# A change to a kernel

A Trainium2 kernel in Tile. Each change is traced through the code before it is run; then its result is given, and at the end why.

## The inputs

From the reference program:

~~~python
D_MODEL = 1024
BATCH = 1
SEQ = 512
DEPTH = 2
N_MIXERS = 4
GROUP_WIDTH = D_MODEL // N_MIXERS
HEAD_DIM = 64
FOX_HEADS = GROUP_WIDTH // HEAD_DIM
RET_HEADS = GROUP_WIDTH // HEAD_DIM
POOL_WINDOWS = (2, 4, 8, 16)
POOL_GROUPS = len(POOL_WINDOWS)
POOL_GROUP_DIM = GROUP_WIDTH // POOL_GROUPS
CONV_WIDTH = 31
CONV_CH = GROUP_WIDTH
N_IN = 3 * GROUP_WIDTH + FOX_HEADS + GROUP_WIDTH + 4 * GROUP_WIDTH + 2 * CONV_CH
D_FF = ((8 * D_MODEL + 3 * 256 - 1) // (3 * 256)) * 256
Q_BLOCK = 128
RET_CHUNK = 128
ROPE_BASE = 10000.0
EPS = 1e-6
kernel_name = "hymba_style_fox_pool_retnet_conformer_trunk"
_drawn_inputs = setup_inputs
def setup_inputs(seed: int = 0) -> dict:
    key = jax.random.key(seed)
    ks = jax.random.split(key, 24)
    f32 = jnp.float32
    D, G = D_MODEL, GROUP_WIDTH
    nrm = lambda k, shape, s: jax.random.normal(k, shape, f32) * s
    return {
        "x": jax.random.normal(ks[0], (BATCH, SEQ, D), f32),
        "c": jax.random.normal(ks[1], (BATCH, D), f32),
        "positions": jnp.broadcast_to(jnp.arange(SEQ, dtype=jnp.int32)[None, :], (BATCH, SEQ)),
        "ada_w": nrm(ks[2], (DEPTH, D, 6 * D), 0.5 * D ** -0.5),
        "ada_b": nrm(ks[3], (DEPTH, 6 * D), 0.01),
        "norm_mix_g": 1.0 + nrm(ks[4], (DEPTH, D), 0.1),
        "norm_ffn_g": 1.0 + nrm(ks[5], (DEPTH, D), 0.1),
        "w_in": nrm(ks[6], (DEPTH, D, N_IN), D ** -0.5),
        "fox_fb": jax.random.uniform(ks[7], (DEPTH, FOX_HEADS), f32, 2.0, 5.0),
        "pool_w": nrm(ks[8], (DEPTH, POOL_GROUPS, POOL_GROUP_DIM, POOL_GROUP_DIM), POOL_GROUP_DIM ** -0.5),
        "pool_scale": 1.0 + nrm(ks[9], (DEPTH, G), 0.1),
        "ret_gn_g": 1.0 + nrm(ks[10], (DEPTH, G), 0.1),
        "conv_w": nrm(ks[11], (DEPTH, CONV_WIDTH, CONV_CH), CONV_WIDTH ** -0.5),
        "conv_b": nrm(ks[12], (DEPTH, CONV_CH), 0.01),
        "conv_ln_g": 1.0 + nrm(ks[13], (DEPTH, CONV_CH), 0.1),
        "conv_ln_b": nrm(ks[14], (DEPTH, CONV_CH), 0.01),
        "w_out": nrm(ks[15], (DEPTH, D, D), D ** -0.5),
        "ffn_w1": nrm(ks[16], (DEPTH, D, D_FF), D ** -0.5),
        "ffn_w3": nrm(ks[17], (DEPTH, D, D_FF), D ** -0.5),
        "ffn_w2": nrm(ks[18], (DEPTH, D_FF, D), D_FF ** -0.5),
        "final_g": 1.0 + nrm(ks[19], (D,), 0.1),
    }
def setup_inputs(seed=0):
    import zlib
    import numpy as np
    out = dict(_drawn_inputs(seed))
    spreads = {}
    factors = {'ada_b': 3.514,
     'pool_scale': 2.87,
     'ret_gn_g': 3.87,
     'conv_b': 8.0,
     'conv_ln_g': 3.671,
     'conv_ln_b': 46.052,
     'fox_fb': 24.328}
    for name, (base, spread) in spreads.items():
        noise = np.random.default_rng([zlib.crc32(name.encode()), seed]).standard_normal(out[name].shape)
        drawn = base * np.exp(spread * noise) if base else spread * noise
        out[name] = __import__('jax').numpy.asarray(drawn.astype(out[name].dtype))
    for name, factor in factors.items():
        out[name] = (out[name] * factor).astype(out[name].dtype)
    return out
~~~

## The kernel

This version passes the check below. Parts that the changes do not touch are left out, as marked.

~~~python
import math
from contextlib import ExitStack
import concourse.bass as bass
import concourse.tile as tile
from concourse import mybir
from concourse._compat import with_exitstack
from concourse.masks import make_identity
F32 = mybir.dt.float32
F32R = mybir.dt.float32r
I32 = mybir.dt.int32
AF = mybir.ActivationFunctionType
# ... lines 12 to 17 stand in the diff
D = 1024
KD = D // P
DEPTH = 2
N_IN = 2564
D_FF = 2816
CONV_W = 31
PAD = CONV_W - 1
EPS = 1e-6
BIG = 1e30
COL = dict(fq=0, fk=256, fv=512, pu=772, rq=1028, rk=1284, rv=1540, rg=1796, cu=2052)
# ... lines 28 to 34 stand in the diff
BUFS = dict(pw=2, ada=KN["bada"], ared=2, qk=4, acs=KN["bacs"], v=2, ff1=1, ff2=1, ff3=1, ff4=1, cumD=2, P=KN["bP"], rP=KN["brP"], PT=KN["bPT"], mx=KN["bmx"], cb=1,
            vs=1, t=KN["bt"], pl=KN["bpl"], rx=KN["brx"], hp=2, hc=2, st=2, r8=KN["br8"])
C_U, C_BIG, C_RC, C_DM, C_XI, C_COL, C_PM = 0, 128, 256, 288, 800, 1056, 1068
N_CST = C_PM + (P if KN["RD"] == "pe" else 0)
@with_exitstack
def trunk(ctx, tc, x, c, positions, ada_w, ada_b, norm_mix_g, norm_ffn_g, w_in, fox_fb,
# ... lines 41 to 47 stand in the diff
    ps = ctx.enter_context(tc.tile_pool(name="ps", bufs=1, space=PSUM))
    dr = ctx.enter_context(tc.tile_pool(name="dr", bufs=2, space=bass.MemoryType.DRAM))
    uid = [0]
    def nm(s):
        uid[0] += 1
        return f"{s}_{uid[0]}"
    def const(shape, name, dt=F32):
        return cp.tile(list(shape), dt, tag=name, name=name)
    def tmp(tag, w=None):
        full = dict(pw=P, ared=32, mx=8, vs=16, ff1=16, ff2=16, ff3=16, ff4=16, t=S, pl=TW, hp=PAD + S, v=1040,
                    st=64, r8=16).get(tag, S)
        t_ = tp.tile([P, full], F32, tag=tag, name=nm(tag), bufs=BUFS[tag])
        return t_[:, 0:full if w is None else w]
    def bank():
        return ps.tile([P, S], F32, tag="mm", name=nm("mm"), bufs=KN["MM"])
    def small():
        return ps.tile([P, S], F32, tag="sm", name=nm("sm"), bufs=KN["SM"])
# ... lines 65 to 70 left out
    def tri(ap, n):
        return ap.rearrange("p (a n) -> p a n", n=n)
# ... lines 73 to 77 left out
    ident = const([P, P], "ident")
    make_identity(nc, ident)
    ones = const([P, P], "ones")
    G.memset(ones, 1.0)
    sel = const([P, 32], "sel")
    hones = const([P, 2], "hones")
    G.memset(hones, 0.0)
    for hh in range(2):
# ... lines 86 to 99 left out
    yh = [const([P, S], f"yh{k}", F32R) for k in range(KD)]
    yl = [const([P, S], f"yl{k}", F32R) for k in range(KD)]
# ... lines 102 to 104 left out
    cact = const([P, KD], "cact")
# ... lines 106 to 109 left out
    for name, _, n in VB:
        voff[name] = rows
        rows += n
    nvec = rows
    vecT = const([P, nvec], "vecT")
    vecH = const([P, nvec], "vecH")
# ... lines 116 to 120 left out
        raw = wp.tile([P, PIECE], F32, tag="raw", name=nm("raw"), bufs=NR)
        return tri(raw[:, 0:nk * nn], nn)
    def fetch_w(src, nk, nn):
        raw = raw_tile(nk, nn)
# ... lines 125 to 132 left out
        h = wp.tile([P, PIECE], F32R, tag="wh", name=nm("wh"), bufs=NW)
# ... lines 134 to 136 left out
        lo = wp.tile([P, PIECE], F32R, tag="wl", name=nm("wl"), bufs=NW)
        V.tensor_tensor(out=lo[:, 0:n], in0=raw, in1=f(h[:, 0:n]), op=ALU.subtract)
# ... lines 139 to 149 left out
    for l in range(DEPTH):
# ... lines 151 to 160 left out
        outs = 0
# ... lines 162 to 176 left out
    tiles = []
# ... lines 178 to 190 left out
    def start_bg(name, g, front=False):
        running.insert(0 if front else len(running), [name, 0.0, g])
        return g
    def step(e):
        try:
            next(e[2])
        except StopIteration:
            running.remove(e)
    def slot(w=1.0):
        for e in list(running):
            e[1] += RATE[cur["layer"]][e[0]] * w * cur["on"]
            while e[1] >= 1.0 and e in running:
                e[1] -= 1.0
                step(e)
    def finish_bg(gens):
        for g in gens:
            for e in [e for e in running if e[2] is g]:
# ... lines 208 to 216 stand in the diff
        PE.matmul(o, ll, rh, start=False, stop=stop)
    FULL = ((0, S),)
    HALF = ((0, H2), (H2, S))
    def group(n, th, tl, nk, cols, done):
        ws = [take() for _ in range(n)]
        banks = banks4()[:n]
        for (a, b) in cols:
# ... lines 224 to 230 stand in the diff
                done(i, banks[i], a, b)
                if b == S:
                    rel()
                slot(2.0 * (b - a) / S)
    def one(th, tl, nk):
        h, lo = take()
        b = bank()
        for k in range(nk):
            if k == 4:
                slot()
            mm3(b, h[:, k], lo[:, k], th[k], tl[k], k == 0, k == nk - 1)
        rel()
        return b
    def token_major(n, done):
        ws = [take() for _ in range(2)]
# ... lines 246 to 255 left out
    def ada_set(l, j, n, pt):
        V.tensor_tensor(out=mod[l][:, j:j + n], in0=pt, in1=adbT[:, l * 48 + j:l * 48 + j + n], op=ALU.add)
    def ada_add(acc, r, kk):
        ck = cact[:, kk:kk + 1]
        if kk == 0:
            V.tensor_scalar(out=acc, in0=r, scalar1=ck, scalar2=None, op0=ALU.mult)
        else:
            V.scalar_tensor_tensor(out=acc, in0=r, scalar=ck, in1=acc, op0=ALU.mult, op1=ALU.add)
# ... lines 264 to 266 left out
    def aux_cols(n):
        aux_at[0] += n
        return aux[:, aux_at[0] - n:aux_at[0]]
    def first_acc(w):
        ring = ["acs"] * KN["bacs"] + ["P"] * KN["bP"] + ["rP"] * KN["brP"] + ["qk"] * 4
        accn[0] += 1
        return tmp(ring[accn[0] % len(ring)], w)
    def first_load(j, n):
        kk = 4 // n
        rs = []
        for k0 in range(0, KD, kk):
            s_ = slotn[0] % 16
            slotn[0] += 1
            r = tp.tile([P, S], F32, tag=("ah", "al")[s_ % 2] + str(s_ // 2), name=nm("ad"), bufs=1)
            r = tri(r, n * P)
# ... lines 282 to 322 stand in the diff
                PE.matmul(pt[32 * q:32 * q + 32, 0:KD], sel, tri(red, 4)[:, :, q], start=True, stop=True)
            ada_set(l, part * KD, KD, pt[:, 0:KD])
            yield
    def make_gs(l, i, k0=0, n=KD):
        o = (8 if i == 0 else 32) + k0
        g = vaT[:, l * 8 + k0:l * 8 + k0 + n] if i == 0 else vecT[:, voff["nf"] + l * 8 + k0:voff["nf"] + l * 8 + k0 + n]
        V.scalar_tensor_tensor(out=gs[l][i][:, k0:k0 + n], in0=mod[l][:, o:o + n], scalar=1.0, in1=g,
                               op0=ALU.add, op1=ALU.mult)
    def token_sums(src, n):
        pt = aux_cols(n)
        for t in range(n):
            PE.matmul(pt[:, t:t + 1], src[:, t * P:(t + 1) * P], ones[:, 0:1], start=True, stop=True)
        return pt
    def rsqrt(out_, ms):
        G.tensor_tensor(out=out_, in0=ms, in1=mhalf[:, 0:ms.shape[-1]], op=ALU.pow)
    def token_rsqrt(pt, n, scale, eng="V"):
        r = tmp("r8")
        if eng == "A":
            A.activation(r[:, 0:n], pt[:, 0:n], AF.Identity, bias=eps, scale=scale)
        else:
            V.tensor_scalar(out=r[:, 0:n], in0=pt[:, 0:n], scalar1=scale, scalar2=EPS, op0=ALU.mult, op1=ALU.add)
        rsqrt(r[:, 8:8 + n], r[:, 0:n])
        return r[:, 8:8 + n]
    def spread(r, n):
        pb = small()
        for t in range(n):
            PE.matmul(pb[:, t * P:(t + 1) * P], r[:, t:t + 1].to_broadcast([P, P]), ident, start=True, stop=True)
        return pb
    def mod_t(l, i, k, u, v, rs):
        y = tmp("t", v - u)
        V.scalar_tensor_tensor(out=y, in0=xT[:, k, u:v], scalar=gs[l][i][:, k:k + 1], in1=rs,
                               op0=ALU.mult, op1=ALU.mult)
# ... lines 355 to 360 left out
    def mod_lo(l, i, k, u, v, y):
        sh = shift(l, i, k)
        V.scalar_tensor_tensor(out=yl[k][:, u:v], in0=y, scalar=sh, in1=f(yh[k][:, u:v]), op0=ALU.add, op1=ALU.subtract)
# ... lines 364 to 367 left out
    class Norm:
        def __init__(self, l, i):
            self.l, self.i, self.acc, self.cnt = l, i, {}, {}
        def chunk(self, k, a, b):
            for (u, v) in HALF:
                if u < a or v > b:
                    continue
                n = self.cnt.get(u, 0)
                if n == 0:
                    self.acc[u] = tmp("P", H2)
                    A.activation(self.acc[u], xT[:, k, u:v], AF.Square)
                else:
                    sq = tmp("PT", H2)
                    A.activation(sq, xT[:, k, u:v], AF.Square)
# ... lines 382 to 390 stand in the diff
        return (tp.tile([P, S], F32R, tag=f"ah{k}", name=nm("ah"), bufs=1),
                tp.tile([P, S], F32R, tag=f"al{k}", name=nm("al"), bufs=1))
    def split(pair, src):
        A.copy(pair[0], src)
        V.tensor_tensor(out=pair[1], in0=src, in1=f(pair[0]), op=ALU.subtract)
    xn, ssq = [], const([P, 4], "ssq0")
    def load_x(t):
        xt = wp.tile([P, PIECE], F32, tag="wh", name=nm("xn"), bufs=NW)[:, 0:D]
        nc.sync.dma_start(xt, x[0, t * P:(t + 1) * P, :])
        xn.append(xt)
    def use_x(t):
        for hf in range(2):
            pt = small()
            for j in range(4):
                PE.transpose(pt[:, j * P:(j + 1) * P], xn[t][:, (hf * 4 + j) * P:(hf * 4 + j + 1) * P], ident)
            (V.tensor_copy if hf else A.copy)(xT[:, hf * 4:hf * 4 + 4, t * P:(t + 1) * P], tri(pt, P))
        junk = wp.tile([P, PIECE], F32, tag="wl", name=nm("xq"), bufs=NW)[:, 0:D]
# ... lines 408 to 419 left out
    pt = small()
# ... lines 421 to 430 left out
    pt = small()
# ... lines 432 to 438 left out
    OF = KN["OF"]
# ... lines 440 to 443 left out
    def first_tasks(si, part):
# ... lines 445 to 452 left out
        at = task("l" + c, k0, load)
        def one(k):
            rk, ck, w = st["r"][k], cact[:, k:k + 1], who[k]
# ... lines 456 to 482 left out
        at = task("p" + c, k0, group, 0.0, (at,))
# ... lines 484 to 496 left out
        at = task("lw" + q, k, load)
        at = task("wh" + q, k, hi, 0.0, (at,))
        return st, task("wl" + q, k, lo, 0.0, (at,))
    def chunk_tasks(k):
# ... lines 501 to 504 left out
        at = task("t", k, tt, 0.0, (put_c[k],))
        at = task("yh", k, lambda: mod_hi(0, 0, k, 0, S, st["t"]), 0.0, (at, put_h[k]))
        at = ready[k] = task("yl", k, lambda: mod_lo(0, 0, k, 0, S, st["t"]), 0.0, (at,))
# ... lines 508 to 513 left out
        if k % 4 == 3:
            wq, atw = weight_tasks(k + k // 4 + 1, k, "q")
            def prodq(i, q):
                h, lo = wq["w"]
                if len(fqb) <= i:
                    fqb.append(small())
                kk = k - 3 + q
                mm3(fqb[i], h[:, q, i * P:(i + 1) * P], lo[:, q, i * P:(i + 1) * P], yh[kk], yl[kk], kk == 0, kk == KD - 1)
            for q in range(4):
                for i in range(2):
                    last[4 + i] = task("mq", k, lambda i=i, q=q: prodq(i, q), (q * 2 + i) * OF["dq"],
# ... lines 525 to 527 left out
        put_c += first_tasks(si, 1)
        put_h += first_tasks(si, 0)
    for k in range(KD):
        chunk_tasks(k)
    tasks.sort(key=lambda e: e[:2])
    with (tc.manual_schedule(engines={dict(V=V, A=A, G=G, P=PE, S=nc.sync)[e].engine for e in KN["MS"]})
# ... lines 534 to 539 stand in the diff
    V.tensor_reduce(out=sel, in_=ident.rearrange("p (a n) -> p n a", n=32), axis=AX.X, op=ALU.add)
    def after(t_, k=KN["GK"], at=0):
# ... lines 542 to 571 stand in the diff
        pi = tp.tile([P, S], I32, tag="rx", name=nm("pi"), bufs=BUFS["rx"])
        after(pi.bitcast(F32))
        nc.sync.dma_start(pi, positions.to_broadcast([P, S]))
        ang = tmp("rx")
        kk = cos_t
        V.tensor_copy(ang, pi)
        V.tensor_scalar(out=ang, in0=ang, scalar1=inv_c, scalar2=None, op0=ALU.mult)
        M = 12582912.0
        V.tensor_scalar(out=kk, in0=ang, scalar1=1.0 / (2 * math.pi), scalar2=M, op0=ALU.mult, op1=ALU.add)
        V.tensor_scalar(out=kk, in0=kk, scalar1=-M, scalar2=None, op0=ALU.add)
        yield
        c1 = 6.28125
        c2 = 0.0019350051879882812
        c3 = 2 * math.pi - c1 - c2
        for cc in (c1, c2, c3):
            V.scalar_tensor_tensor(out=ang, in0=kk, scalar=-cc, in1=ang, op0=ALU.mult, op1=ALU.add)
        lim = 3.1415925
        V.tensor_scalar(out=ang, in0=ang, scalar1=lim, scalar2=-lim, op0=ALU.min, op1=ALU.max)
        yield
        A.activation(sin_t, ang, AF.Sin)
        if KN["RD"] != "pe":
            V.tensor_scalar(out=sin_t, in0=sin_t, scalar1=sgn_c, scalar2=None, op0=ALU.mult)
        V.scalar_tensor_tensor(out=ang, in0=ang, scalar=-1.0, in1=ang, op0=ALU.mult, op1=ALU.max)
        A.activation(cos_t, ang, AF.Sin, bias=hpi, scale=-1.0)
        yield
    mix = [None] * 8
    def held(k):
        return tp.tile([P, S], F32, tag=k, name=nm(k), bufs=1)
    def conv_glu(ab, gb):
        hp = tmp("hp", PAD + S)
        G.memset(hp[:, 0:PAD], 0.0)
        sg = tmp("t")
        A.activation(sg, gb, AF.Tanh, scale=0.5)
        V.scalar_tensor_tensor(out=hp[:, PAD:], in0=sg, scalar=1.0, in1=ab, op0=ALU.add, op1=ALU.mult)
        return hp
    def conv_gen(l, hps):
        hcs = [tmp("hc") for _ in range(2)]
        for j in range(2):
            A.activation(hcs[j], hps[j][:, 0:S], AF.Identity, scale=cwT[:, l, j, 0:1], bias=col("cb", l * 2 + j))
        for t in range(1, CONV_W):
            for j in range(2):
                V.scalar_tensor_tensor(out=hcs[j], in0=hps[j][:, t:t + S], scalar=cwT[:, l, j, t:t + 1],
                                       in1=hcs[j], op0=ALU.mult, op1=ALU.add)
            yield
        yield
        pm = small()
        for j in range(2):
            PE.matmul(pm, ones, hcs[j], start=j == 0, stop=j == 1)
        for j in range(2):
            V.scalar_tensor_tensor(out=hcs[j], in0=pm, scalar=-1.0 / 256, in1=hcs[j], op0=ALU.mult, op1=ALU.add)
        sqs = [tmp("t") for _ in range(2)]
        for j in range(2):
# ... lines 624 to 630 stand in the diff
            V.tensor_tensor(out=hcs[j], in0=hcs[j], in1=rs, op=ALU.mult)
            A.activation(hcs[j], hcs[j], AF.Identity, scale=hcol("clg", l * 2 + j), bias=hcol("clb", l * 2 + j))
            A.activation(sqs[j], hcs[j], AF.Tanh)
            V.scalar_tensor_tensor(out=hcs[j], in0=sqs[j], scalar=1.0, in1=hcs[j], op0=ALU.add, op1=ALU.mult)
            mix[6 + j] = act_pair(6 + j)
            split(mix[6 + j], hcs[j])
        yield
    def log_forget(l, ff):
        z = tmp("ff1")
        V.tensor_tensor(out=tri(z, 4), in0=ff, in1=fb[:, l:l + 1, :].to_broadcast([P, 4, 4]), op=ALU.add)
        t1 = tmp("ff2")
        V.scalar_tensor_tensor(out=t1, in0=z, scalar=-1.0, in1=z, op0=ALU.mult, op1=ALU.min)
        A.activation(t1, t1, AF.Exp)
        w = tmp("ff3")
        V.tensor_scalar(out=w, in0=t1, scalar1=1.0, scalar2=None, op0=ALU.add)
        d = tmp("ff4")
        V.scalar_tensor_tensor(out=d, in0=w, scalar=-1.0, in1=t1, op0=ALU.add, op1=ALU.subtract)
        A.activation(w, w, AF.Ln)
        V.tensor_tensor(out=w, in0=d, in1=w, op=ALU.subtract)
        V.scalar_tensor_tensor(out=z, in0=z, scalar=0.0, in1=w, op0=ALU.min, op1=ALU.add)
        return tri(z, 4)
    def fox_gen(l, q, k, v):
# ... lines 653 to 672 stand in the diff
            cds[h] = cd
        def scores(pair, i):
            w = (i + 1) * P
            sts = [small(), small()]
            for hh in range(2):
                r0 = 64 * hh
                PE.matmul(sts[hh][:, 0:w], q[pair][r0:r0 + 64, i * P:w], k[pair][r0:r0 + 64, 0:w], start=True, stop=True)
            for hh in range(2):
                h, st = 2 * pair + hh, sts[hh]
                cb, cd = cbs[h], cds[h]
                pr = tmp("P")
                mx = tmp("mx")
                V.tensor_tensor_reduce(out=pr[:, i * P:w], in0=st[:, i * P:w], in1=cd[:, i * P:w], scale=1.0,
                                       scalar=3e38, op0=ALU.add, op1=ALU.min, accum_out=mx[:, 0:1])
                m = mx[:, 0:1]
                if i > 0:
                    V.tensor_tensor_reduce(out=pr[:, 0:i * P], in0=st[:, 0:i * P], in1=cb[:, 0:i * P], scale=1.0,
                                           scalar=3e38, op0=ALU.add, op1=ALU.min, accum_out=mx[:, 1:2])
                    m = mx[:, 2:3]
                    V.scalar_tensor_tensor(out=m, in0=mx[:, 0:1], scalar=mx[:, 1:2], in1=mx[:, 0:1],
                                           op0=ALU.min, op1=ALU.min)
                A.activation(pr[:, 0:w], pr[:, 0:w], AF.Exp, bias=m, scale=-1.0, accum_out=mx[:, 4:5])
                V.reciprocal(mx[:, 5:6], mx[:, 4:5])
                V.tensor_scalar(out=pr[:, 0:w], in0=pr[:, 0:w], scalar1=mx[:, 5:6], scalar2=None, op0=ALU.mult)
                prob[h, i] = pr
        def turn(pair, i):
            w = (i + 1) * P
            for h in (2 * pair, 2 * pair + 1):
                pr = prob.pop((h, i))
                tt = small()
                for j in range(i + 1):
                    PE.transpose(tt[:, j * P:(j + 1) * P], pr[:, j * P:(j + 1) * P], ident)
                prT[h, i] = tmp("PT")
# ... lines 706 to 724 stand in the diff
            if s_ >= 2:
                weigh(*todo[s_ - 2])
            if s_ < n:
                scores(*todo[s_])
            yield
            if 0 <= s_ - 1 < n:
                turn(*todo[s_ - 1])
            if s_ == 3:
                decay(2)
                decay(3)
            yield
    def rope(l, xs, o, scale):
        sw = tmp("rx")
        if KN["RD"] == "pe":
            pt = small()
            PE.matmul(pt, cs[:, C_PM:C_PM + P], xs, start=True, stop=True)
        else:
            pt = sw
            for a in range(4):
                getattr(nc, KN["RD"]).dma_start(sw[32 * a:32 * a + 32, :], xs[32 * (a ^ 1):32 * (a ^ 1) + 32, :])
        V.tensor_tensor(out=o, in0=xs, in1=cos_t, op=ALU.mult)
        V.tensor_tensor(out=sw, in0=pt, in1=sin_t, op=ALU.mult)
        V.tensor_tensor(out=o, in0=o, in1=sw, op=ALU.add)
# ... lines 748 to 754 stand in the diff
        for n in range(4):
            PE.transpose(kt[:, n * P:(n + 1) * P], k[:, n * P:(n + 1) * P], ident)
        km = tmp("rP")
        for hh in range(2):
            A.activation(tri(km, P)[:, :, hh * 64:(hh + 1) * 64], tri(kt, P)[:, :, hh * 64:(hh + 1) * 64],
                         AF.Identity, scale=ccol(4 + 2 * pair + hh))
        sts = [small(), small()]
        for n in range(4):
            for hh in range(2):
                r0 = 64 * hh
                PE.matmul(sts[hh][:, n * P:(n + 1) * P], k[r0:r0 + 64, n * P:(n + 1) * P],
                          q[r0:r0 + 64, n * P:(n + 1) * P], start=True, stop=True)
        prs = []
        for hh in range(2):
            h = 2 * pair + hh
            pr = tmp("rP")
# ... lines 771 to 784 left out
        for n in range(3):
            s_ = tp.tile([P, 64], F32, tag="st", name=nm("st"), bufs=6)
            if n == 0:
                V.tensor_copy(s_, kv[:, 0:64])
            else:
                V.scalar_tensor_tensor(out=s_, in0=st[-1], scalar=ccol(8 + pair), in1=kv[:, n * 64:(n + 1) * 64],
                                       op0=ALU.mult, op1=ALU.add)
            st.append(s_)
        yield
        po = small()
        for n in range(4):
            for hh in range(2):
                h = 2 * pair + hh
                PE.matmul(po[64 * hh:64 * hh + 64, n * P:(n + 1) * P], v[:, n, h * 64:(h + 1) * 64],
                          prs[hh][:, n * P:(n + 1) * P], start=n == 0, stop=False)
        for n in range(1, 4):
            for hh in range(2):
# ... lines 802 to 814 stand in the diff
        o = outs[pair] = tmp("qk")
        V.scalar_tensor_tensor(out=o, in0=po, scalar=hcol("gng", l * 2 + pair), in1=sg[pair], op0=ALU.mult, op1=ALU.mult)
        pb = small()
        for t in range(4):
            for hh in range(2):
                PE.matmul(pb[64 * hh:64 * hh + 64, t * P:(t + 1) * P],
                          r[:, 2 * t + hh:2 * t + hh + 1].to_broadcast([P, 64]), ident, start=True, stop=True)
        V.tensor_tensor(out=o, in0=o, in1=pb, op=ALU.mult)
        mix[4 + pair] = act_pair(4 + pair)
        split(mix[4 + pair], o)
        yield
    LP = 16
    def pool_mix(l, j, u):
        pw = tmp("pw")
        if l == 0:
            after(pw)
        G.memset(pw, 0.0)
        for i in range(2):
            nc.sync.dma_start(pw[i * 64:(i + 1) * 64, i * 64:(i + 1) * 64], pool_w[l, 2 * j + i])
        bufs_ = [tmp("pl"), tmp("pl")]
        def shifted(cur, n, d, lo):
            G.memset(n[:, 0:LP], 0.0)
            if lo:
                A.copy(n[0:lo, LP:], cur[0:lo, LP:])
# ... lines 839 to 842 left out
            cur, free = shifted(cur, free, d, lo), cur
        dl = free[:, 0:S]
        V.tensor_tensor(out=dl[:, 0:16], in0=cur[:, LP:LP + 16], in1=cs[:, C_RC + 16 * j:C_RC + 16 * (j + 1)],
                        op=ALU.mult)
        V.tensor_tensor(out=dl[:, 0:16], in0=dl[:, 0:16], in1=u[:, LP:LP + 16], op=ALU.subtract)
# ... lines 848 to 853 stand in the diff
        A.activation(o, pm, AF.Identity, scale=col("psc", l * 2 + j))
        mix[2 + j] = act_pair(2 + j)
        split(mix[2 + j], o)
        yield
    class Final:
        def __init__(self):
            self.fg = [tmp("rP"), tmp("rP")]
            for i in range(2):
                nc.sync.dma_start(self.fg[i], final_g[i * S:(i + 1) * S].rearrange("(o d) -> o d", o=1).to_broadcast([P, S]))
# ... lines 863 to 876 left out
        def first(self, t):
# ... lines 878 to 880 left out
            sq = tmp("t")
# ... lines 882 to 884 left out
        def second(self, t):
            xo, st = self.xo[t], self.st[t]
            pt = self.trans(t, 1)
            sq = tmp("t")
# ... lines 889 to 893 left out
            V.scalar_tensor_tensor(out=x2, in0=pt, scalar=st[:, 4:5], in1=self.fg[1], op0=ALU.mult, op1=ALU.mult)
# ... lines 895 to 897 left out
    def res_add(l, gcol, n, b, u, v, nrm):
        V.scalar_tensor_tensor(out=xT[:, n, u:v], in0=b[:, u:v], scalar=mod[l][:, gcol + n:gcol + n + 1],
                               in1=xT[:, n, u:v], op0=ALU.mult, op1=ALU.add)
        if nrm is not None:
            nrm.chunk(n, u, v)
    def put(lst):
        def g(i, b, u, v):
            if v == S:
                lst.append(b)
        return g
    for l in range(DEPTH):
        cur["layer"] = l
# ... lines 910 to 921 stand in the diff
        for j in range(2):
# ... lines 923 to 928 stand in the diff
            A.copy(tri(fv, 260)[:, t, :], b[:, 0:260])
        token_major(260, fv_out)
        fg = start_bg("fox", fox_gen(l, fq, fk, fv), KL("FRONT", l))
        for _ in range(KL("FB", l)):
            step([e for e in running if e[0] == "fox"][0])
        slot()
        pg, sg, rq, rk, vbox, ro = [], [], [], [], [], {}
        rgens = [start_bg("ret", ret_gen(l, pair, rq, rk, vbox, ro, sg)) for pair in range(2)]
        def do_pu():
            for j in range(2):
                ub = one(yh, yl, KD)
                finish_bg(pg)
                u = tmp("pl")
                A.copy(u[:, LP:LP + S], ub)
                G.memset(u[:, 0:LP], 0.0)
                pg[:] = [start_bg("pool", pool_mix(l, j, u))]
                slot()
        def do_r(lst, sc):
            finish_bg(early[0:1])
            for j in range(2):
                b = one(yh, yl, KD)
                xs = tmp("rx")
                A.copy(xs, b)
                o = tmp("qk")
                rope(l, xs, o, cs[:, C_XI + j * P:C_XI + (j + 1) * P] if sc else None)
                lst.append(o)
                slot()
        def do_rv():
            rv = tmp("v", 1024)
            sums = tmp("vs")
            def rv_out(t, b):
                V.tensor_reduce(out=sums[:, 4 * t:4 * t + 4], in_=tri(b[:, 0:256], 64), axis=AX.X, op=ALU.add)
                V.scalar_tensor_tensor(out=tri(tri(rv, 256)[:, t, :], 64),
                                       in0=sums[:, 4 * t:4 * t + 4].rearrange("p (h o) -> p h o", o=1).to_broadcast([P, 4, 64]),
                                       scalar=-1.0 / 64, in1=tri(b[:, 0:256], 64), op0=ALU.mult, op1=ALU.add)
            token_major(256, rv_out)
            vbox.append(rv)
            slot()
# ... lines 967 to 973 stand in the diff
                slot()
        def prod_out(b, h, lo, c, q, k, u, v, start, stop):
            c0 = (c % 2) * P
            mm3(b[:, u:v], h[:, q, c0:c0 + P], lo[:, q, c0:c0 + P], mix[k][0][:, u:v], mix[k][1][:, u:v], start, stop)
        def do_o():
            if not outs:
                finish_bg(pg)
                finish_bg([cg])
                if l == 0:
                    while gate1[0] < 1:
                        step([e for e in running if e[0] == "ada"][0])
            i = len(outs)
            outs.append(i)
            h, lo = take()
            qs = KL("OA", l)
# ... lines 989 to 996 left out
        outs = []
# ... lines 998 to 1000 left out
        N1 = KL("N1", l)
        NH = KL("NH", l)
        N1 = min(N1, 8 - NH)
# ... lines 1004 to 1025 left out
        cur["on"] = KL("OUTP", l)
        if l == 0:
            make_gs(0, 1)
        for i in range(N1, 8 - NH):
# ... lines 1030 to 1032 left out
            if i % 2:
                rel()
            res_add(l, 16, i, b, 0, S, norm2)
            slot()
        banks = banks_of(NH)
        for u, v in HALF:
# ... lines 1039 to 1045 stand in the diff
                    rel()
                res_add(l, 16, i, b, u, v, norm2)
                slot(0.5)
        start_bg("adaV", ada_gen(l, (5,)))
        last_l = l == DEPTH - 1
        nrm = Final() if last_l else Norm(l + 1, 0)
        f0 = 0
        for si, nseg in enumerate(SEGS):
            acts = []
            def glu(b1, b3, idx):
                t_ = tmp("t")
                A.activation(t_, b1, AF.Silu)
                V.tensor_tensor(out=t_, in0=t_, in1=b3, op=ALU.mult)
                pr = act_pair(idx)
                split(pr, t_)
                acts.append(pr)
# ... lines 1062 to 1075 left out
            if si == 0:
                finish_bg([e[2] for e in running])
                if l == 0:
                    start_bg("adaV", ada_gen(1, (0, 1, 2, 3, 4)))
            last = si == len(SEGS) - 1
            ah = [p_[0] for p_ in acts]
            al = [p_[1] for p_ in acts]
# ... lines 1083 to 1088 left out
                    make_gs(1, 0)
                    make_gs(1, 1)
                cur["on"] = 0.0
                group(4, ah, al, nseg, HALF, lambda i, b, u, v: res_add(l, 40, 4 + i, b, u, v, nrm))
            else:
                for i in range(4, 8):
# ... lines 1095 to 1101 stand in the diff
def _constants():
    import numpy as np
    p = np.arange(P)
    cst = np.zeros((P, N_CST), np.float32)
    cst[:, C_U:C_U + P] = p[None, :] >= p[:, None]
    cst[:, C_BIG:C_BIG + P] = np.where(p[None, :] <= p[:, None], 0.0, BIG)
    if KN["RD"] == "pe":
        cst[:, C_PM:C_PM + P] = (p[:, None] == (p[None, :] ^ 32)) * np.where(p[None, :] % 64 < 32, -1.0, 1.0)
    half = (p % 32).astype(np.float32)
    cst[:, C_COL] = np.power(np.float32(10000.0), -half / np.float32(32.0))
# ... lines 1112 to 1122 left out
    for j in range(2):
        lh = np.where(p < 64, lg[2 * j], lg[2 * j + 1])
# ... lines 1125 to 1127 left out
def kernel(**inputs):
# ... lines 1129 to 1133 left out
    for name, a in [(n, inputs[n]) for n in _INS] + [("cst", _constants())]:
        a = _np.ascontiguousarray(a)
        arrays[f"in_{name}"] = a
        args.append(nc.dram_tensor(f"in_{name}", a.shape, mybir.dt.from_np(a.dtype), kind="ExternalInput").ap())
    args.append(nc.dram_tensor("out_0", (1, S, D), F32, kind="ExternalOutput").ap())
# ... lines 1139 to 1142 left out
~~~

## The check

Each version is built for the chip and then run in the instruction-level simulator with its race detector on. The run must end, and the outputs must be finite and agree with the reference within bounds. A version can fail by a data race, a semaphore race, a deadlock, NaN or inf, wrong values, a read of memory that it has not written, or a refusal by the build. The simulator fills memory that was never written with NaN and refuses most reads of bytes that still belong to an earlier tile. Tile gives a tile its slot at its first write; tiles of one tag take their slots in the order in which the code first writes them, while other ready work may be reordered; a deadlock over slots is found when the kernel is built.

## Change 1, to the kernel above

~~~diff
--- before.py
+++ after.py
@@ -12,6 +12,7 @@
 ALU = mybir.AluOpType
 AX = mybir.AxisListType
 PSUM = bass.MemoryType.PSUM
+SYNC = mybir.DependencyInfo(mybir.DependencyClass.Sync, mybir.DependencyReason.DATA)
 P = 128
 S = 512
 H2 = S // 2
@@ -28,7 +29,7 @@
 SEGS = (8, 7, 7)
 PIECE = 1040
 TW = 528
-KN = {'GA': 3, 'GA1': 3, 'TR': 'V', 'NH': 5, 'NH1': 5, 'ST': ((0, 1), (1, 1), (2, 2), (4, 1), (5, 1), (6, 1), (7, 1)), 'MO': 'pu rk rq rg rv o o o o', 'MO1': 'pu rk rv rq o o o rg o', 'GK': 4, 'RD': 'sync', 'MM': 3, 'SM': 4, 'FB': 1, 'FB1': 2, 'OUTP': 0.0, 'FRONT': 1, 'FRONT1': 0, 'r_rot': 2, 'r_ada': 0.6, 'r_conv': 0.7, 'r_fox': 0.85, 'r_ret': 1, 'r_pool': 0.3, 'r_adaV': 0.4, 'q_conv': 1, 'q_fox': 1.2, 'q_ret': 2, 'q_pool': 0.4, 'q_adaV': 1, 'bP': 4, 'bPT': 2, 'bt': 3, 'brx': 2, 'bmx': 6, 'br8': 4, 'bpl': 3, 'brP': 3, 'bada': 3, 'bacs': 3, 'NR': 2, 'NW': 4, 'N1': 3, 'N11': 1, 'YLG': 9, 'SC': ('AVPPPGPA', 'GGPAVVPP', 'VVVVVVPP', 'VVVVVGVP', 'AAVPAVVP', 'VVVVVVVP', 'VVVVVVVP', 'AAVPAVVP'), 'SH': ('AVAPPPPP', 'VPPPPPAP', 'AAGAAAPP', 'AAAAAAPP', 'AAAAAAGP', 'AVVGAAVG', 'AAAAAAPP', 'AAAAAAPP'), 'MS': '', 'OF': {'lc': -1.907, 'lwq': -2.817, 'lw': -2.364, 'lh': -2.036, 'sc': -1.65, 'ds': 0.034, 'sh': -2.846, 'pc': -0.763, 'mc': -2.466, 'ph': -0.991, 'mh': 0.907, 't': 0.871, 'yh': -1.858, 'yl': 0.927, 'wh': -0.208, 'wl': -2.386, 'whq': -1.469, 'wlq': -0.219, 'mm': 0.333, 'mq': -0.566, 'dq': 0.84}, 'KB': (-4.084, -0.552, 1.672, 3.163, 4.202, 4.915, 6.134, 7.492), 'OA': (1, 0, 2, 3), 'OA1': (0, 1, 3, 2), 'OB': (1, 2, 0, 3), 'OB1': (1, 3, 0, 2), 'OUTP1': 3.0}
+KN = {'GA': 3, 'GA1': 3, 'TR': 'V', 'NH': 5, 'NH1': 5, 'ST': ((0, 1), (1, 1), (2, 2), (4, 1), (5, 1), (6, 1), (7, 1)), 'MO': 'rk rq rv pu rg o o o o', 'MO1': 'rk rq rv pu rg o o o o', 'GK': 4, 'RD': 'sync', 'MM': 3, 'SM': 4, 'FB': 1, 'FB1': 1, 'OUTP': 0.0, 'FRONT': 1, 'FRONT1': 0, 'r_rot': 2, 'r_ada': 0.9, 'r_conv': 1.3, 'r_fox': 1, 'r_ret': 1, 'r_pool': 1, 'r_adaV': 0.4, 'q_conv': 1.3, 'q_fox': 1, 'q_ret': 1, 'q_pool': 1, 'q_adaV': 1, 'bP': 4, 'bPT': 2, 'bt': 3, 'brx': 2, 'bmx': 6, 'br8': 4, 'bpl': 3, 'brP': 4, 'bada': 3, 'bacs': 2, 'NR': 2, 'NW': 4, 'N1': 3, 'N11': 1, 'YLG': 9, 'SC': ('AVPPPGPA', 'GGPAVVPP', 'VVVVVVPP', 'VVVVVGVP', 'AAVPAVVP', 'VVVVVVVP', 'VVVVVVVP', 'AAVPAVVP'), 'SH': ('AVAPPPPP', 'VPPPPPAP', 'AAGAAAPP', 'AAAAAAPP', 'AAAAAAGP', 'AVVGAAVG', 'AAAAAAPP', 'AAAAAAPP'), 'MS': '', 'OF': {'lc': -1.907, 'lwq': -2.817, 'lw': -2.364, 'lh': -2.036, 'sc': -1.65, 'ds': 0.034, 'sh': -2.846, 'pc': -0.763, 'mc': -2.466, 'ph': -0.991, 'mh': 0.907, 't': 0.871, 'yh': -1.858, 'yl': 0.927, 'wh': -0.208, 'wl': -2.386, 'whq': -1.469, 'wlq': -0.219, 'mm': 0.333, 'mq': -0.566, 'dq': 0.84}, 'KB': (-4.084, -0.552, 1.672, 3.163, 4.202, 4.915, 6.134, 7.492), 'OA': (1, 0, 2, 3), 'OA1': (0, 1, 3, 2), 'OB': (1, 2, 0, 3), 'OB1': (1, 3, 0, 2), 'OUTP1': 3.0}
 NW, NR = KN["NW"], KN["NR"]
 KL = lambda n, l: KN[n + "1"] if l else KN[n]
 RATE = tuple({k[2:]: v for k, v in KN.items() if k.startswith(p)} for p in ("r_", "q_"))
@@ -41,7 +42,17 @@
           pool_w, pool_scale, ret_gn_g, conv_w, conv_b, conv_ln_g, conv_ln_b, w_out,
           ffn_w1, ffn_w3, ffn_w2, final_g, cst, out):
     nc = tc.nc
-    V, A, G, PE = nc.vector, nc.scalar, nc.gpsimd, nc.tensor
+    V, A, G = nc.vector, nc.scalar, nc.gpsimd
+    fixed = [False]
+    class PE:
+        @staticmethod
+        def matmul(*a, **kw):
+            m = nc.tensor.matmul(*a, **kw)
+            return tc.keep_in_program_order(m) if fixed[0] else m
+        @staticmethod
+        def transpose(*a, **kw):
+            m = nc.tensor.transpose(*a, **kw)
+            return tc.keep_in_program_order(m) if fixed[0] else m
     cp = ctx.enter_context(tc.tile_pool(name="cp", bufs=1))
     wp = ctx.enter_context(tc.tile_pool(name="wp", bufs=4))
     tp = ctx.enter_context(tc.tile_pool(name="tp", bufs=2))
@@ -208,9 +219,12 @@
                 while e in running:
                     step(e)
     pending = []
-    def flush():
-        while pending:
-            pending.pop(0)()
+    def flush(n=1):
+        for e in list(pending):
+            e[0] -= n
+            if e[0] <= 0:
+                pending.remove(e)
+                e[1]()
     def mm3(o, lh, ll, rh, rl, start, stop):
         PE.matmul(o, lh, rh, start=start, stop=False)
         PE.matmul(o, lh, rl, start=False, stop=False)
@@ -224,7 +238,7 @@
             for i in range(n):
                 h, lo = ws[i]
                 for k in range(nk):
-                    if k == 4:
+                    if k % 2:
                         flush()
                     mm3(banks[i][:, a:b], h[:, k], lo[:, k], th[k][:, a:b], tl[k][:, a:b],
                         k == 0, k == nk - 1)
@@ -282,41 +296,56 @@
             nc.sync.dma_start(r, ada_w[0, k0 * P:(k0 + kk) * P, j * P:(j + n) * P].rearrange("(k p) n -> p k n", p=P))
             rs += [r[:, k] for k in range(kk)]
         return rs
-    def ada_load(l, j, k):
-        r = tmp("ada")
+    def ada_load(l, j, k, nk, n):
+        r = tp.tile([P, 2 * S], F32, tag="ada", name=nm("ada"), bufs=BUFS["ada"])
         if l == 0 and j < 5 * KD:
             after(r)
         elif j >= 5 * KD and KL("GA", l) >= 0:
             after(r, KL("GA", l), S - 1)
-        nc.sync.dma_start(r, ada_w[l, k * P:(k + 1) * P, j * P:(j + 4) * P])
-        return r
+        t_ = tri(r, n * P)
+        nc.sync.dma_start(t_, ada_w[l, k * P:(k + nk) * P, j * P:(j + n) * P].rearrange("(k p) n -> p k n", p=P))
+        return t_
     gate1 = [0]
-    def ada_gen(l, parts, on_pe=False):
+    def ada_pe_gen(l, parts):
+        js = [part * KD + jj for part in parts for jj in range(KD)]
+        ld = [ada_load(l, js[0], 0, KD, 1), ada_load(l, js[1], 0, KD, 1)]
+        acc = None
+        for n in range(len(js) + 1):
+            yield
+            if acc is not None:
+                pt = aux_cols(1)
+                PE.matmul(pt, acc[:, 0:P], sel[:, 0:1], start=True, stop=True)
+                ada_set(l, js[n - 1], 1, pt)
+                gate1[0] += n == KD and l == 0
+            if n == len(js):
+                break
+            r = ld.pop(0)
+            pt = small()
+            for half in range(2):
+                for q in range(4):
+                    k = 4 * half + q
+                    PE.matmul(pt[32 * q:32 * q + 32, 0:P], cact[:, k:k + 1].to_broadcast([P, 32]), r[:, k],
+                              start=half == 0, stop=half == 1)
+            acc = tmp("pw")
+            A.copy(acc, pt[:, 0:P])
+            if n + 2 < len(js):
+                ld.append(ada_load(l, js[n + 2], 0, KD, 1))
+    def ada_gen(l, parts):
         for part in parts:
-            gate1[0] += part == 3 and l == 0
-            red = None if on_pe else tmp("ared")
+            red = tmp("ared")
             for jj in range(0, KD, 4):
                 j = part * KD + jj
                 acc = tmp("acs")
-                for k in range(KD):
-                    ada_add(acc, ada_load(l, j, k), k)
-                    if k % 2 and k < KD - 1:
+                for k in range(0, KD, 2):
+                    r = ada_load(l, j, k, 2, 4)
+                    for q in range(2):
+                        ada_add(acc, r[:, q], k + q)
+                    if k < KD - 2:
                         yield
-                if on_pe:
-                    yield
-                    yield
-                    pt = aux_cols(4)
-                    for i in range(4):
-                        PE.matmul(pt[:, i:i + 1], acc[:, i * P:(i + 1) * P], ones[:, 0:1], start=True, stop=True)
-                    ada_set(l, j, 4, pt)
-                    yield
-                    continue
                 at = tmp("acs")
                 V.transpose(at, acc)
                 V.tensor_reduce(out=red[:, jj * 4:jj * 4 + 16], in_=tri(at, 32), axis=AX.X, op=ALU.add)
                 yield
-            if on_pe:
-                continue
             yield
             pt = small()
             for q in range(4):
@@ -382,9 +411,12 @@
                     V.tensor_tensor(out=self.acc[u], in0=self.acc[u], in1=sq, op=ALU.add)
                 self.cnt[u] = n + 1
                 if n + 1 == KD:
-                    pending.append(lambda u=u, v=v: self.finish(u, v))
-        def finish(self, u, v):
-            rs = spread(token_rsqrt(token_sums(self.acc[u], 2), 2, 1.0 / D, KN["TR"]), 2)[:, 0:H2]
+                    pending.append([3, lambda u=u, v=v: self.sums(u, v)])
+        def sums(self, u, v):
+            r = token_rsqrt(token_sums(self.acc[u], 2), 2, 1.0 / D, KN["TR"])
+            pending.append([4, lambda: self.finish(u, v, r)])
+        def finish(self, u, v, r):
+            rs = spread(r, 2)[:, 0:H2]
             for k in range(KD):
                 modulate(self.l, self.i, k, u, v, rs)
     def act_pair(k):
@@ -534,6 +566,7 @@
           if KN["MS"] else ExitStack()):
         for _, _, fn in tasks:
             fn()
+    fixed[0] = True
     tiles.extend([None] * 10)
     place["take"] = 10
     rel(10)
@@ -542,30 +575,35 @@
         G.tensor_copy(t_[:, 0:1], f(yl[k][:, at:at + 1]))
     after(cs)
     nc.sync.dma_start(cs, cst)
-    vec = tmp("t", P)
+    vec = tmp("rx", P)
     after(vec)
     for name, src, n in VB:
         nc.sync.dma_start(vec[voff[name]:voff[name] + n, :], src.rearrange("l (k p) -> (l k) p", p=P))
-    pt = small()
-    PE.transpose(pt[:, 0:nvec], vec[0:nvec, :], ident[0:nvec, 0:nvec])
-    V.tensor_copy(vecT, pt[:, 0:nvec])
-    V.tensor_scalar(out=vecH, in0=vecT, scalar1=0.5, scalar2=None, op0=ALU.mult)
     cwT = const([P, DEPTH, 2, 32], "cwT")
+    cws = []
     for l in range(DEPTH):
-        cw = tmp("t", 256)
+        cw = tmp("hc", 256)
         after(cw)
         nc.sync.dma_start(cw[0:CONV_W, :], conv_w[l])
-        pt = small()
-        for j in range(2):
-            PE.transpose(pt[:, j * 32:j * 32 + CONV_W], cw[0:CONV_W, j * P:(j + 1) * P], ident[0:CONV_W, 0:CONV_W])
-        for j in range(2):
-            V.tensor_scalar(out=cwT[:, l, j, 0:CONV_W], in0=pt[:, j * 32:j * 32 + CONV_W], scalar1=0.5, scalar2=None,
-                            op0=ALU.mult)
+        cws.append(cw)
     fb = const([P, DEPTH, 4], "fb")
     after(fb[:, 0, :])
     after(fb[:, 1, :])
     for l in range(DEPTH):
         nc.sync.dma_start(fb[:, l, :], fox_fb[l:l + 1, :].to_broadcast([P, 4]))
+    def params():
+        pt = small()
+        PE.transpose(pt[:, 0:nvec], vec[0:nvec, :], ident[0:nvec, 0:nvec])
+        V.tensor_copy(vecT, pt[:, 0:nvec])
+        V.tensor_scalar(out=vecH, in0=vecT, scalar1=0.5, scalar2=None, op0=ALU.mult)
+        for l in range(DEPTH):
+            pt = small()
+            for j in range(2):
+                PE.transpose(pt[:, j * 32:j * 32 + CONV_W], cws[l][0:CONV_W, j * P:(j + 1) * P],
+                             ident[0:CONV_W, 0:CONV_W])
+            for j in range(2):
+                V.tensor_scalar(out=cwT[:, l, j, 0:CONV_W], in0=pt[:, j * 32:j * 32 + CONV_W], scalar1=0.5,
+                                scalar2=None, op0=ALU.mult)
     cos_t = const([P, S], "cos_t")
     sin_t = const([P, S], "sin_t")
     def rotary_gen():
@@ -624,7 +662,9 @@
             A.activation(sqs[j], hcs[j], AF.Square)
         yield
         V.tensor_tensor(out=sqs[0], in0=sqs[0], in1=sqs[1], op=ALU.add)
+        yield
         rs = token_rsqrt(token_sums(sqs[0], 4), 4, 1.0 / 256)
+        yield
         yield
         rs = spread(rs, 4)
         for j in range(2):
@@ -653,20 +693,21 @@
         v = tri(v, 260)
         lf = log_forget(l, v[:, :, 256:260])
         yield
+        yield
         pt = small()
         for b in range(4):
             for t in range(b, 4):
                 PE.matmul(pt[0:4, t * P:(t + 1) * P], lf[:, b, :], upper if t == b else ones, start=b + t == 0,
                           stop=b == 3)
-        cum = held("al1")
+        cum = tmp("cb")
         A.copy(cum[0:4, :], pt[0:4, :])
-        cbs = [held("ah0"), held("al0"), held("ah1"), tmp("cb")]
+        cbs = [held("ah1"), held("al1"), held("ah6"), held("al6")]
         cd = dr.tile([4, S], F32, tag="cum", name=nm("cumd"))
         A.dma_start(cd, cum[0:4, :])
         for h in range(4):
             nc.sync.dma_start(cbs[h], cd[h:h + 1, :].to_broadcast([P, S]))
         yield
-        cds, prob, prT, outp = {}, {}, {}, {}
+        cds, prob, prT = {}, {}, {}
         def decay(h):
             cd = tmp("cumD")
             V.tensor_tensor(out=tri(cd, P), in0=tri(cbs[h], P), in1=tri(bigm, P).to_broadcast([P, 4, P]), op=ALU.add)
@@ -706,19 +747,19 @@
                 A.copy(prT[h, i][:, 0:w], tt[:, 0:w])
         def weigh(pair, i):
             if i == 0:
-                outp[pair] = small()
+                mix[pair] = act_pair(pair)
+            po = small()[:, 0:P]
             pts = [prT.pop((2 * pair + hh, i)) for hh in range(2)]
             for j in range(i + 1):
                 for hh in range(2):
                     h = 2 * pair + hh
-                    PE.matmul(outp[pair][64 * hh:64 * hh + 64, i * P:(i + 1) * P], v[:, j, h * 64:(h + 1) * 64],
+                    PE.matmul(po[64 * hh:64 * hh + 64, :], v[:, j, h * 64:(h + 1) * 64],
                               pts[hh][:, j * P:(j + 1) * P], start=j == 0, stop=j == i)
-            if i == 3:
-                mix[pair] = act_pair(pair)
-                split(mix[pair], outp[pair])
+            split([p_[:, i * P:(i + 1) * P] for p_ in mix[pair]], po)
         todo = [(p_, i) for p_ in range(2) for i in range(4)]
         decay(0)
         decay(1)
+        yield
         yield
         n = len(todo)
         for s_ in range(n + 2):
@@ -748,7 +789,9 @@
         if scale is not None:
             V.tensor_tensor(out=tri(o, P), in0=tri(o, P), in1=tri(scale, P).to_broadcast([P, 4, P]), op=ALU.mult)
     def ret_gen(l, pair, q, k, vbox, outs, sg):
-        while (pair == 1 and 0 not in outs) or len(k) <= pair or len(q) <= pair:
+        while (pair == 1 and "po" not in outs) or len(k) <= pair or len(q) <= pair:
+            yield
+        for _ in range(3 - 2 * pair):
             yield
         q, k = q[pair], k[pair]
         kt = small()
@@ -802,13 +845,15 @@
                 r0 = 64 * hh
                 PE.matmul(po[r0:r0 + 64, n * P:(n + 1) * P], st[n - 1][r0:r0 + 64, :],
                           q[r0:r0 + 64, n * P:(n + 1) * P], start=False, stop=n == 3)
-        sq = tmp("t")
+        outs["po"] = True
+        sq = tmp("rP")
         A.activation(sq, po, AF.Square)
         yield
         pt = aux_cols(8)
         for t in range(4):
             PE.matmul(pt[:, 2 * t:2 * t + 2], sq[:, t * P:(t + 1) * P], hones, start=True, stop=True)
         r = token_rsqrt(pt, 8, 1.0 / 64)
+        yield
         yield
         while len(sg) <= pair:
             yield
@@ -848,6 +893,8 @@
         V.scalar_tensor_tensor(out=dl[:, 16:], in0=cur[:, LP + 16:], scalar=ccol(2 + j), in1=u[:, LP + 16:LP + S],
                                op0=ALU.mult, op1=ALU.subtract)
         yield
+        if j:
+            yield
         pm = small()
         PE.matmul(pm, pw, dl, start=True, stop=True)
         o = cur[:, 0:S]
@@ -910,12 +957,13 @@
         cur["on"] = 0.0
         early = []
         if l == 0:
-            early = [start_bg("rot", rotary_gen()), start_bg("ada", ada_gen(0, (2, 3, 4), True))]
+            early = [start_bg("rot", rotary_gen()), start_bg("ada", ada_pe_gen(0, (2, 3, 4)))]
         else:
             cub = []
             group(4, yh, yl, KD, HALF, put(cub))
         hps = [conv_glu(cub[2 * j], cub[2 * j + 1]) for j in range(2)]
-        cg = start_bg("conv", conv_gen(l, hps))
+        if l:
+            cg = start_bg("conv", conv_gen(l, hps))
         cur["on"] = 1.0
         fq = [held("ah4"), held("al4")]
         fk = [held("ah5"), held("al5")]
@@ -923,6 +971,9 @@
             A.activation(fq[j], fqb[j] if l == 0 else one(yh, yl, KD), AF.Copy, scale=-0.125)
         for j in range(2):
             A.copy(fk[j], one(yh, yl, KD))
+            if l == 0 and j == 0:
+                params()
+                cg = start_bg("conv", conv_gen(l, hps))
             slot()
         fv = tmp("v")
         def fv_out(t, b):
@@ -967,7 +1018,7 @@
         def do_rg():
             for j in range(2):
                 gb = one(yh, yl, KD)
-                s_ = tmp("hp", S)
+                s_ = tmp("pl", S)
                 A.activation(s_, gb, AF.Tanh, scale=0.5)
                 V.scalar_tensor_tensor(out=s_, in0=s_, scalar=1.0, in1=gb, op0=ALU.add, op1=ALU.mult)
                 sg.append(s_)
@@ -1039,7 +1090,7 @@
             for i in range(8 - NH, 8):
                 b = banks[i - 8 + NH]
                 for q in range(4):
-                    if q == 2:
+                    if q % 2:
                         flush()
                     prod_out(b, *tile_of(i), i, q, (0, 1, 4, 5)[q], u, v, q == 0, q == 3)
                 if v == S and i % 2:
@@ -1095,7 +1146,8 @@
                     res_add(l, 40, i, one(ah, al, nseg), 0, S, None)
                     slot()
             f0 += nseg
-    flush()
+    flush(99)
+    flush(99)
 _INS = ["x", "c", "positions", "ada_w", "ada_b", "norm_mix_g", "norm_ffn_g", "w_in", "fox_fb", "pool_w",
         "pool_scale", "ret_gn_g", "conv_w", "conv_b", "conv_ln_g", "conv_ln_b", "w_out", "ffn_w1", "ffn_w3",
         "ffn_w2", "final_g"]
~~~

### Trace

1. The diff, hunk by hunk.
 - `SYNC` is a new constant with no printed use.
 - `KN`: order becomes `rk rq rv pu rg o o o o`, rates change, `brP` 3→4, `bacs` 3→2, `FB1` 2→1.
 - `PE` becomes a wrapper that keeps matmuls and transposes in program order once `fixed[0]` is set, after the first-phase tasks.
 - `flush` becomes a countdown, called at odd `k` in `group` and at odd `q` in the output loop.
 - `ada_load` takes [P, 1024] tiles. `ada_pe_gen` is new, with tag `pw` for `acc`, `small()` and one aux column per step.
 - `Norm.finish` splits into `sums` and `finish`.
 - `vec` moves to tag `rx`, the `cw` tiles to `hc`. `params()` is deferred, and conv starts after it in layer 0.
 - Fox: `cum` in `cb`, `cbs` in ah1, al1, ah6, al6. `weigh` uses one small bank per block.
 - Ret: pair 1 starts on `"po"`, `sq` in `rP`. `sg` tiles in `pl`. Extra yields appear.

2. `ada_pe_gen` arithmetic. Quadrant q gets `cact[:, k]` broadcast to 32 columns times `r[:, k]`, with k = q and then 4+q, `start=half == 0`. Zero regions on trn2 are per bank and 32-partition quadrant, as the Trainium skill's PSUM page says, so four groups in one bank do not clear each other. Each of the 32 rows holds the same partial sum. `sel[:, 0:1]` is one at p = 0, 32, 64, 96, so `acc.T @ sel` adds the four quadrants once, giving [P,1]. `js` is 16..39; at n=1 column 16 is set, at n=8 column 23 and `gate1` rises, at n=24 column 39. `sel` is reduced before the layers. Values agree with the old path.

3. Shapes and slots of `ada`. `KD*1*P` = 1024 and `2*4*P` = 1024 both fit `2 * S`. Live loads are n, n+1 and n+2, and r(n)'s matmuls are emitted before load n+2 is requested: three slots suffice. `acs` with two holds `acc` and `at`; the next `acc` takes the finished one's slot.

4. Does `pw` (2 slots) jam? In layer 0 a pool `pw` lives across about three slots, and one `acc` across one step. The old `acc` is read by its matmul before the new one is made, in the same step, so at most two are live. Closed.

5. Space. `ada` grows from 3×2 KiB to 3×4 KiB, `rP` gains 2 KiB and `acs` loses 2 KiB: net 6 KiB. The constants are partly left out, so no exact total can be formed.

6. Does the delayed norm leave matmuls reading old `yh`? In the output loop there are 2 flushes per i, five i per half. The first half's entry starts at 3 after i=7 of half 0. In half 1, i=3 gives two ticks and i=4, q=1 runs `sums`; the new entry is not in the copied list. Four more ticks end at i=6, q=1: `finish(0, ...)` is emitted before the loop ends. The second half needs 3+4 = 7 ticks; a FFN group over half columns gives 4 per weight piece, and a glu needs at least two pieces, so 8 ticks precede the second half. That FFN call itself is left out.

7. Layer crossing: `group(4, ah, al, nseg, HALF, ...)` with nseg=7 flushes at k=1,3,5. Half 0's entry reaches `sums` at i=0, k=5 and `finish` at i=2, k=1 of half 1. Half 1's entry ends inside the first half of layer 1's `group(4, yh, yl, KD, HALF, put(cub))`, at tick 7 of 16. That half reads only columns 0:256, so order is right.

8. `rx`: vec, pi, ang with two slots. `ang` may be requested in the slot inside the first `fk` product, before `params()`. It then waits for vec's transpose, emitted right after. That transpose and the products before it need nothing from `ang`, so PE order makes no cycle. `hc`: the two `cw` tiles are read in `params()`, before `conv_gen` is started. `vecT` and `cwT` are read first by conv, after `params()`.

9. `pl` with three slots: u0, two, u1, two, s0, s1. Pool 1's first step runs at the `slot()` ending `do_pu` (rate 1) and finishes with u1. In rg j=0 the inner slot passes the extra yield, and the outer slot emits pm, `o` and the split. s0 takes u1's slot; s1 follows once all of pool 1 is emitted. No wait on later PE work.

10. Ret: `rP` per pair on printed lines is km, pr, pr, sq, four slots; pair 1 begins after `outs["po"]`, and sq0 is requested in that same step. Both `po` banks may be held until `sg`, since the rg products come later on PE. That leaves two of four small banks for pairs such as `sts`, whose readers need no later PE. `r8`: two ret rows plus conv's make three of four.

11. Does the new `cbs` location make a cycle? Heads 0 and 1 use ah1/al1, last read in `scores(0,3)`; `act_pair(1)` comes at `weigh(1,0)`, later. Heads 2 and 3 use ah6/al6, read through `scores(1,3)`, while conv's `mix[6]` takes the same tags. The fox request must come first: conv needs over 31 steps, fox writes `cbs` at step 3, so it does.

12. The reverse danger is in `do_o`: it finishes conv and its products can read `mix[6]`. If `scores(1,3)` were emitted after those matmuls, fixed PE order would close a cycle. Fox steps: scores(s) is step 6+2s, so (1,3) is step 20. `FB` gives 1, the following slot 2, rk to 6, rq to 10, rv's closing slot 11, pu 15, rg 19, plus the slots inside `token_major`. One slot there reaches 20; its body is left out. With a slot per token block the count is 23. This is the thinnest margin found and the printed lines leave it unsettled.

13. `weigh`: `po` is [P,128], hh picks separate quadrant pairs, `start=j == 0`; the slices of `mix[pair]` are each written once for i=0..3. `cum` in `cb` is read by the DMA alone. Legal and complete.

14. Weighing: arithmetic, flush counts and tag orders hold on the printed lines. The riskiest new access is `cbs[2]` in ah6, with `mix[6]` needed by in-order PE work; the count in step 12 closes it if `token_major` slots at least once, otherwise a deadlock comes at build. The second risk is the 6 KiB of growth. The forecast is a pass, with deadlock the likeliest failure.

Verdict before the run: it passes the check (chance of passing: 68 in 100).

### Result

The version passed the check. It also gave the right result on a Trainium2 chip.

## Why change 1 passed

A near version deadlocked:

~~~text
DeadlockException: Deadlock detected!
Tile ah_381_2082 (needed by I-2087, InstTensorCopy from kernel.py::426) is waiting for a slot of tag 'ah1' of pool 'tp' (bufs=1); all of that tag's slots are held by ah1_206_1199.
Tile wh_431_2316 (needed by I-2317, InstTensorCopy from kernel.py::145) is waiting for a slot of tag 'wh' of pool 'wp' (bufs=4); all of that tag's slots are held by wh_320_1796, wh_323_1802, wh_360_1992, wh_401_2162.
Tile raw_470_2513 (needed by I-2514, InstDMACopy from kernel.py::139) is waiting for a slot of tag 'raw' of pool 'wp' (bufs=2); all of that tag's slots are held by raw_430_2313, raw_455_2435.
[cut]
~~~

From that version to this one (the hunks that bear on the fault; 3 others are left out):

~~~diff
--- before.py
+++ after.py
@@ -700,7 +700,7 @@
                 PE.matmul(pt[0:4, t * P:(t + 1) * P], lf[:, b, :], upper if t == b else ones, start=b + t == 0,
                           stop=b == 3)
-        cum = held("al1")
+        cum = tmp("cb")
         A.copy(cum[0:4, :], pt[0:4, :])
-        cbs = [held("ah0"), held("al0"), held("ah1"), tmp("cb")]
+        cbs = [held("ah1"), held("al1"), held("ah6"), held("al6")]
         cd = dr.tile([4, S], F32, tag="cum", name=nm("cumd"))
         A.dma_start(cd, cum[0:4, :])
~~~

The easiest break is where `weigh` now calls `act_pair(pair)` under `if i == 0:`. That call requests `ah1`/`al1` for pair 1 in loop trip `s_` = 6. In that trip `weigh(1,0)` is written before `scores(1,2)`, and `scores(1,3)` comes in trip 7.

The near version had `cbs = [held("ah0"), held("al0"), held("ah1"), tmp("cb")]`, so `ah1` held head 2's decay row, which `scores` still reads as `cb` in those later trips. Its message says so: `ah_381_2082` waits for tag `ah1` (bufs=1), held by `ah1_206_1199`. The first name is `act_pair`'s form, the second `held`'s. The rest is likely: each unsplit `po` keeps a small bank while the PE order is fixed, until the later scores cannot run. The list is cut and names no bank.

`cbs = [held("ah1"), held("al1"), held("ah6"), held("al6")]` prevents this. Heads 0 and 1 finish with `ah1`/`al1` in `scores(0,3)`, trip 3, three trips before the request. Heads 2 and 3 use `ah6`/`al6`, wanted next only by conv near its end. The first kernel had the near version's placement, but called `act_pair` under `if i == 3:`, after every score of that pair.

The deciding rule, that a tile waits for its tag's slot, comes from the message and the stated check.

The trace in hindsight. Step 11 decided it: `ah1`/`al1` are "last read in `scores(0,3)`", before `weigh(1,0)`. That is the point where the near version jammed. The recounts agree: `scores(1,3)` is fox step 20, printed slots reach 19, `weigh(1,0)` is step 18, and the tag growth is 6 KiB.

Step 12 rested on the left-out body of `token_major`, step 5 on left-out constants, and step 6 partly on the left-out FFN call. The pass settles that the build meets no slot cycle on `ah6`/`al6` and that the space suffices; it does not show the slot count inside `token_major`. The chip run, separately, gave the right result.

To carry over. When an output tile is requested earlier in a software-pipelined loop, check that the tile already holding its single-slot tag has had its last read written before that request, above all when matmul order is fixed.
